# A change to a kernel

A Trainium2 kernel in raw Bass. Each change is traced through the code before it is run; then its result is given, and at the end why.

## The inputs

From the reference program:

~~~python
D_MODEL = 1024
BATCH = 1
SEQ = 256
DEPTH = 2
N_MIXERS = 2
CONV_WIDTH = 31
SSM_GROUP = 16
SSM_GROUPS = D_MODEL // SSM_GROUP
SSM_STATE = 64
DT_MIN = 1e-3
DT_MAX = 1e-1
D_FF_DENSE = 2816
N_EXPERTS = 8
TOP_K = 2
D_FF_EXPERT = 3584
NORM_EPS = 1e-6
N_CONV_LAYERS = (DEPTH + 1) // 2
N_SSM_LAYERS = DEPTH // 2
kernel_name = "hybrid_conformer_s5_moe_adaln"
F32 = jnp.float32
~~~

The reference program's inputs, by name, type and shape:

~~~text
x: float32 [1, 256, 1024]
c: float32 [1, 1024]
mod_w: float32 [2, 1024, 6144]
mod_b: float32 [2, 6144]
norm1_g: float32 [2, 1024]
norm2_g: float32 [2, 1024]
conv_w_pw1: float32 [1, 1024, 2048]
conv_b_pw1: float32 [1, 2048]
conv_w_dw: float32 [1, 31, 1024]
conv_b_dw: float32 [1, 1024]
conv_ln_g: float32 [1, 1024]
conv_ln_b: float32 [1, 1024]
conv_w_pw2: float32 [1, 1024, 1024]
conv_b_pw2: float32 [1, 1024]
ssm_a_re: float32 [1, 64, 64]
ssm_a_im: float32 [1, 64, 64]
ssm_log_dt: float32 [1, 64]
ssm_b_re: float32 [1, 64, 64, 16]
ssm_b_im: float32 [1, 64, 64, 16]
ssm_c_re: float32 [1, 64, 16, 64]
ssm_c_im: float32 [1, 64, 16, 64]
ssm_d: float32 [1, 1024]
ssm_w_glu: float32 [1, 1024, 2048]
ssm_b_glu: float32 [1, 2048]
ffn_w_gate: float32 [1, 1024, 2816]
ffn_w_up: float32 [1, 1024, 2816]
ffn_w_down: float32 [1, 2816, 1024]
moe_w_router: float32 [1, 1024, 8]
moe_b_router: float32 [1, 8]
moe_w_gate: float32 [1, 8, 1024, 3584]
moe_w_up: float32 [1, 8, 1024, 3584]
moe_w_down: float32 [1, 8, 3584, 1024]
final_norm_g: float32 [1024]
~~~

## The kernel

This version passes the check below. Parts that the changes do not touch are left out, as marked.

~~~python
from contextlib import ExitStack
import numpy as np
import concourse.bass as bass
from concourse import mybir
F32 = mybir.dt.float32
F32R = mybir.dt.float32r
I32 = mybir.dt.int32
ACT = mybir.ActivationFunctionType
ALU = mybir.AluOpType
AX = mybir.AxisListType
P = 128
D, T, DEPTH = 1024, 256, 2
KC = D // P
TB = T // P
TAPS = 31
PE_TAPS, POOL_TAPS = 2, 8
S5_TURNS = {2: (0, 1), 4: (2, 3, 4), 6: (5, 6, 7)}
TAP_RING = 4
GROUPS, GC, NS = 64, 16, 64
TILES = GROUPS * NS // P
FD, FE, NE = 2816, 3584, 8
FBLOCKS = FD // 256
EPS = 1e-6
EARLY_SLOTS = 4
SH1, SC1, G1, SH2, SC2, G2 = range(6)
MOD_ORDER = [(0, SC1), (0, SH1), (0, SC2), (0, SH2), (0, G1), (0, G2),
             (1, SC1), (1, SH1), (1, G1), (1, SC2), (1, SH2), (1, G2)]
CONV_MODS, NORM_MODS, FFN_MODS, S5_MODS = 2, 4, 6, 8
FFN_MOD_BLOCKS = (2, 4, 6, 8)
def early_stream():
    mods = [("mod", 2 * k + h) for k in range(len(MOD_ORDER)) for h in range(2)]
    tiles = mods[:2 * CONV_MODS]
    for q in range(4):
        tiles += [("pw1", q), mods[2 * CONV_MODS + q]]
    tiles += mods[2 * NORM_MODS:2 * NORM_MODS + 2] + [("pw2", q) for q in range(2)]
    late = mods[2 * FFN_MODS:2 * S5_MODS]
    for b in range(FBLOCKS):
        tiles.append(("gu", b))
        if b == 0:
            tiles += mods[2 * NORM_MODS + 2:2 * FFN_MODS]
        if b in FFN_MOD_BLOCKS:
            tiles.append(late.pop(0))
        if b:
            tiles.append(("down", b - 1))
    tiles.append(("down", FBLOCKS - 1))
    tiles += mods[2 * S5_MODS:]
    tiles += [("glu", q) for q in range(4)]
    assert not late
    return tiles
STREAM = early_stream()
SHIFT = -len(STREAM) % EARLY_SLOTS
WHERE = {(k, i): n for n, (k, i) in enumerate(STREAM)}
DMAS_OF = {"mod": 1, "pw1": 2, "pw2": 1, "gu": 2, "down": 1, "glu": 2}
def slot_of(n):
    return (n + SHIFT) % EARLY_SLOTS
def arrived_count(n):
    return 16 * sum(DMAS_OF[STREAM[m][0]] for m in range(n + 1) if slot_of(m) == slot_of(n))
def consumed(n):
    kind, i = STREAM[n]
    return {"mod": ("mod_part", i + 1),
            "pw1": ("pair_done", 2 * i + 2), "glu": ("pair_done", KC + 2 * i + 2),
            "pw2": ("pw2_done", 4 * i + 4), "gu": ("gu_done", 2 * i + 2),
            "down": ("down_used", 2 * i + 2)}[kind]
def split_units():
    out = [("pw2", q, h) for q in range(2) for h in range(2)]
    for b in range(FBLOCKS):
        out += [("gu", b, k) for k in range(2)]
        if b:
            out.append(("down", b - 1, 0))
    out.append(("down", FBLOCKS - 1, 0))
    return out + [("glu", q, k) for q in range(4) for k in range(2)]
UNITS = split_units()
UNIT = {x: n for n, x in enumerate(UNITS)}
def unit_used(u):
    kind, i, k = UNITS[u]
    return {"pw2": ("pw2_done", 4 * i + 2 * k + 2), "gu": ("gu_done", 2 * i + k + 1),
            "down": ("down_used", 2 * i + 2), "glu": ("pair_done", KC + 2 * i + k + 1)}[kind]
FT = FE // 512
def expert_halves():
    out = []
    for j in range(FT):
        out += [("G", j, h) for h in range(2)] + [("U", j, h) for h in range(2)]
        if j >= 2:
            out += [("D", j - 2, h) for h in range(2)]
    return out + [("D", j, h) for j in (FT - 2, FT - 1) for h in range(2)]
HALVES = expert_halves()
NH = len(HALVES)
AT = {x: n for n, x in enumerate(HALVES)}
RAW_SLOTS = 14
HI_SLOTS, LO_SLOTS = 3, 2
assert NH % RAW_SLOTS == 0 and NH % HI_SLOTS == 0 and NH % LO_SLOTS == 0
HW = 2048
T_AFTER = {AT[("U", j + 1, 1)]: j for j in range(FT - 1)}
T_AFTER[AT[("D", FT - 3, 1)]] = FT - 1
NCOMB = 2 * TB
COMB_AFTER = {AT[("U", m, 1)]: m for m in range(NCOMB)}
COMB_SLOTS = list(COMB_AFTER)
SEL_T_AFTER = AT[("U", 4, 1)]
GATHER_AFTER = {AT[("D", FT - 3, 1)]: 0, AT[("D", FT - 2, 1)]: 1}
MAX_WIDE = 3
MAX_ITEMS = NE + 1
MAX_ROWS = NE + MAX_WIDE + 1
MAGIC = 1.5 * 2.0 ** 23
LOG2E = 1.4426950408889634
LN2_HI, LN2_LO = 0.693359375, -2.12194440e-4
TWO_PI = [6.28125, 0.0019350051879882812, 3.0199159819567e-7]
EXP_COEF = [1.0 / 5040, 1.0 / 720, 1.0 / 120, 1.0 / 24, 1.0 / 6, 0.5, 1.0]
ROWS = {}
# ... lines 109 to 119 left out
ROW_TILES = [96, 128, TAPS * KC - 128, 112, 96]
def trunk(nc, x, c, mod_w, mod_b, norm1_g, norm2_g, w_pw1, b_pw1, w_dw, b_dw, ln_g, ln_b, w_pw2,
# ... lines 122 to 124 left out
    with ctx:
        BASE = 16512
        def at(name, shape, offset, dtype=F32):
            return nc.alloc_sbuf_tensor_at(name, shape, dtype, offset=BASE + offset)
        def sem(name):
            return ctx.enter_context(nc.semaphore(name))
        KB = 1024
# ... lines 132 to 134 left out
        LOW = 80 * KB
# ... lines 136 to 145 left out
        sq = at("sq", [P, KC, T], LOW + 24 * KB)
        y_hi = at("y_hi", [P, KC, T], LOW + 24 * KB, F32R)
        prod = at("prod", [P, 4, 2, T], LOW + 24 * KB)
        B = 112 * KB
        x_tok = at("x_tok", [P, TB, D], B)
        PAD = T + TAPS - 1
        upad = at("upad", [P, KC, PAD], B + 8 * KB)
        conv = at("conv", [P, KC, T], B + 17 * KB + 512)
# ... lines 154 to 180 left out
        M = 192 * KB
# ... lines 182 to 208 left out
        R = M + 15168
# ... lines 210 to 227 left out
        psum = [ctx.enter_context(nc.psum_tensor(f"bank{n}", [P, 512], F32)) for n in range(8)]
        def col(name, i=0):
            tile, r, _ = ROWS[name]
            return cols[:, tile, r + i:r + i + 1]
        def colv(name, i, n):
            tile, r, _ = ROWS[name]
            return cols[:, tile, r + i:r + i + n]
        def dw(tap, kc):
            r = tap * KC + kc
            return cols[:, 1 + r // P, r % P:r % P + 1]
        def early(n, parts):
            s = slot_of(n)
            return ring[:, s * 4096:(s + 1) * 4096].rearrange("p (k n) -> p k n", k=parts)
        def unit_views(u):
            kind, i, k = UNITS[u]
            s = slot_of(WHERE[(kind, i)])
            hi = ehi[:, u % 2, :]
            if kind == "down":
                w, lo = (t[:, s * 4096:s * 4096 + 2048].rearrange("p (k g n) -> p k g n", k=2, g=2)
                         for t in (ring, ring_lo))
                return w, lo, hi.rearrange("p (k g n) -> p k g n", k=2, g=2)
            w, lo = (t[:, s * 4096:(s + 1) * 4096].rearrange("p (k n) -> p k n", k=KC)
                     for t in (ring, ring_lo))
            if kind == "pw2":
                w, lo = (t[:, :, k * 256:(k + 1) * 256].rearrange("p k (g n) -> p k g n", g=2) for t in (w, lo))
            else:
                w, lo = (t.rearrange("p k (g n) -> p k g n", g=2)[:, :, :, k * P:(k + 1) * P] for t in (w, lo))
            return w, lo, hi.rearrange("p (k g n) -> p k g n", k=KC, g=2)
# ... lines 256 to 269 left out
        conv_ready, mean_sum, cent_ready = sem("conv_ready"), sem("mean_sum"), sem("cent_ready")
# ... lines 271 to 279 left out
        blk_ready, blk_t, blk_c = sem("blk_ready"), sem("blk_t"), sem("blk_c")
# ... lines 281 to 309 left out
        TABLES_AT = [0, 4, 4] + [3] * 8
        NB = 16
        def mod_place(m):
            if m < 2 * FFN_MODS:
                return psum[3 + 3 * (m % 2)], psum[2], modacc[:, m % 2, :].rearrange("p (a n) -> p a n", a=2)
            if m < 2 * S5_MODS:
                return psum[6], psum[7], tmp[:, :, T:2 * T]
            return psum[6], psum[7], modacc_s5[:, :].rearrange("p (a n) -> p a n", a=2)
        def mc(l, v, kc=None):
            a = modc[:, l * 6 + v, :]
            return a if kc is None else a[:, kc:kc + 1]
        CONSUMED = {"mod_part": mod_part, "pair_done": pair_done,
                    "pw2_done": pw2_done, "gu_done": gu_done, "down_used": down_used}
        def tap_adds(q):
            return q // POOL_TAPS * (POOL_TAPS - 1) + max(q % POOL_TAPS, 1)
        DVE_FROM = PE_TAPS + POOL_TAPS
# ... lines 326 to 343 left out
        ROW_NAMES = sorted(ROWS, key=lambda name: name != "c")
        def load_rows(eng, names):
            for name in names:
                tile, r, k = ROWS[name]
                dst = ldt_rows[r:r + k, 0:2] if name == "log_dt" else rows[r:r + k, tile, :]
                eng.dma_start(dst, row_srcs[name]).then_inc(rows_in, 16)
# ... lines 350 to 422 left out
        def _(pool):
# ... lines 424 to 428 left out
            pool.iota(iota_t[:, :], pattern=[[1, T]], base=0, channel_multiplier=0,
                      allow_small_or_imprecise_dtypes=True).then_inc(consts, 1)
            pool.memset(upad[:, :, 0:TAPS - 1], 0.0).then_inc(ones_pad, 1)
            for n in range(2):
                pool.memset(bblk[n][:, :, :], 0.0).then_inc(ones_pad, 1)
            pool.iota(iota_e[:, :], pattern=[[1, NE]], base=0, channel_multiplier=0,
                      allow_small_or_imprecise_dtypes=True).then_inc(consts, 1)
            for q in range(KC * POOL_TAPS):
                n, k = q // POOL_TAPS, q % POOL_TAPS
# ... lines 438 to 448 left out
            pool.wait_ge(y_ready, 2 * KC)
            pool.wait_ge(blk_c, 8)
            own = 1
            for n, i in enumerate(S5_TABLE_ORDER):
# ... lines 453 to 476 left out
            pool.iota(iota_s[:, :], pattern=[[1, P]], base=0, channel_multiplier=0,
                      allow_small_or_imprecise_dtypes=True).then_inc(consts, 1)
            pool.memset(tri[:, :], 1.0).then_inc(pool_own, 1)
            pool.wait_ge(pool_own, own + 1)
# ... lines 481 to 483 left out
        def _(act):
# ... lines 485 to 491 left out
            act.activation(cond[:, :, :], colv("c", 0, KC).unsqueeze(2).broadcast_to([P, KC, 32]),
                           ACT.Silu).then_inc(cond_ready, 1)
            for n in range(4):
                act.wait_ge(x_t, n + 1)
                act.activation(hT[:, 2 * n:2 * n + 2, :], psum[4 + n % 2][:, :].rearrange("p (k t) -> p k t", k=2),
                               ACT.Copy).then_inc(h_ready, 1)
            def squares(src, dst, ready, first):
                for kc in range(KC):
                    act.wait_ge(ready, first(kc))
                    act.activation(dst[:, kc, :], src[:, kc, :], ACT.Square).then_inc(sq_ready, 1)
            def root(k):
                act.wait_ge(var_ready, k + 1)
                act.activation(nrm[:, 1, :], nrm[:, 0, :], ACT.Sqrt).then_inc(std_ready, 1)
            def split_hi(u):
                t = WHERE[UNITS[u][:2]]
                act.wait_ge(arr[slot_of(t)], arrived_count(t))
                if u >= 2:
                    name, count = unit_used(u - 2)
                    act.wait_ge(CONSUMED[name], count)
                w, _, hi = unit_views(u)
                act.activation(hi, w, ACT.Copy).then_inc(ehi_ready, 1)
            def y_split_hi(dst, g, ready, count):
                act.wait_ge(ready, count)
                act.activation(dst[:, 4 * g:4 * g + 4, :], yT[:, 4 * g:4 * g + 4, :], ACT.Copy).then_inc(yhi_ready, 1)
            def shifted(k, func, gain, shift, src, split=False):
                for kc in range(KC):
                    act.wait_ge(raw_ready, k * KC + kc + 1)
                    act.activation(yT[:, kc, :], src[:, kc, :], func, scale=gain(kc),
                                   bias=shift(kc)).then_inc(y_ready, 1)
                    if split and kc % 4 == 3:
                        y_split_hi(y_hi, kc // 4, y_ready, k * KC + kc + 1)
            def mod_copy(m):
                act.wait_ge(mod_part, m + 1)
                bank, _, dst = mod_place(m)
                if m >= 2:
                    act.wait_ge(mod_sum, m - 1)
                act.activation(dst, bank[:, :].rearrange("p (a n) -> p a n", a=2), ACT.Copy).then_inc(mod_acc, 1)
            def mod_vector(k):
                act.wait_ge(mod_sum, 2 * k + 2)
                act.activation(modraw[:, k, :], mod_place(2 * k)[1][:, 0:KC], ACT.Copy).then_inc(mod_raw, 1)
            def s5_copies(ns):
                for n in ns:
                    act.wait_ge(blk_t, n + 1)
                    src = psum[3 + 3 * (n % 2)][:, :].rearrange("p (k s) -> p k s", k=4)
                    dst = (bbT[n // 2] if n < 4 else cT[n // 2 - 2])[:, (n % 2) * 4:(n % 2) * 4 + 4, :]
                    act.activation(dst, src, ACT.Copy).then_inc(blk_c, 1)
            squares(hT, sq, h_ready, lambda kc: kc // 2 + 1)
            root(0)
            act.wait_ge(trig_in, 1)
            act.activation(sp5[:, 11, :], sp5[:, 8, :], ACT.Sin).then_inc(trig, 1)
            act.activation(sp5[:, 12, :], sp5[:, 8, :], ACT.Sin, scale=0.5).then_inc(trig, 1)
            for k in range(CONV_MODS):
                mod_copy(2 * k)
                mod_copy(2 * k + 1)
                mod_vector(k)
            act.wait_ge(modc_ready, 2)
            act.wait_ge(ab_ready, 1)
            shifted(0, ACT.Identity, lambda kc: ab[:, 0, kc:kc + 1], lambda kc: mc(0, SH1, kc), yT)
            def diagonals(n):
                if n >= 2:
                    act.wait_ge(taps_done, n - 1)
                for k in range(PE_TAPS):
                    ins = act.activation(diag[:, n % 2, k, :], ident[:, :], ACT.Copy, scale=dw(k, n))
                ins.then_inc(diag_made, 1)
            def products(n):
                act.wait_ge(pair_used, n + 1)
                for k in range(POOL_TAPS):
                    q = n * POOL_TAPS + k
                    if q >= TAP_RING:
                        act.wait_ge(tapsum_ready, tap_adds(q - TAP_RING))
                    act.activation(tapped[:, q % TAP_RING, :], upad[:, n, PE_TAPS + k:PE_TAPS + k + T],
                                   ACT.Copy, scale=dw(PE_TAPS + k, n)).then_inc(tapped_ready, 1)
            def sigmoids(k0, bias):
                if k0 == 0:
                    act.wait_ge(var_ready, 1)
                    diagonals(0)
                for n in range(KC):
                    act.wait_ge(pair_done, k0 + n + 1)
                    if k0 + n >= 2:
                        act.wait_ge(pair_used, k0 + n - 1)
                    act.activation(tmp[:, n % 2, 0:T], psum[4 + n % 2][:, T:2 * T], ACT.Sigmoid,
                                   bias=bias(n)).then_inc(sig_ready, 1)
                    if k0 == 0 and n % 2:
                        m = 2 * CONV_MODS + n // 2
                        mod_copy(m)
                    if k0 == 0:
                        s5_copies(S5_TURNS.get(n, ()))
                    if k0 == 0 and n + 1 < KC:
                        diagonals(n + 1)
                    if k0 == 0:
                        products(n)
                    if k0 == 0 and n % 4 == 3:
                        mod_vector(m // 2)
                    if k0 and n + 2 < KC:
                        split_hi(UNIT[("glu", 0, 0)] + n + 2)
            sigmoids(0, lambda n: col("b_pw1", KC + n))
            split_hi(0)
            split_hi(1)
            squares(conv, sq, cent_ready, lambda kc: kc + 1)
            root(1)
            mod_copy(2 * NORM_MODS)
            mod_copy(2 * NORM_MODS + 1)
            shifted(1, ACT.Silu, lambda kc: col("ln_g", kc), lambda kc: col("ln_b", kc), conv, split=True)
            mod_vector(NORM_MODS)
            act.activation(cond_late[:, :, :], cond[:, :, :], ACT.Copy).then_inc(cond_ready, 1)
            act.wait_ge(ab_ready, 3)
            for n in range(KC):
                act.wait_ge(pw2_done, n + 1)
                if n >= 2:
                    act.wait_ge(h2_ready, n - 1)
                act.activation(tmp[:, n % 2, 0:T], psum[4 + n % 2][:, 0:T], ACT.Identity,
                               scale=mc(0, G1, n), bias=ab[:, 2, n:n + 1]).then_inc(pw2_tmp, 1)
                if n in (1, 3, 5):
                    split_hi(n // 2 + 2)
            squares(hT, conv, h2_ready, lambda kc: kc + 1)
            split_hi(5)
            root(2)
            mod_copy(2 * NORM_MODS + 2)
            mod_copy(2 * NORM_MODS + 3)
            shifted(2, ACT.Identity, lambda kc: ab[:, 1, kc:kc + 1], lambda kc: mc(0, SH2, kc), yT, split=True)
            mod_vector(NORM_MODS + 1)
            def sin_tables(n):
                act.wait_ge(frac_ready, n + 1)
                act.activation(tabs[:, n, :], tabc[:, n, :], ACT.Sin, scale=6.2831840).then_inc(act_own, 1)
                if n >= 2:
                    act.wait_ge(sin_ready, n - 1)
                act.activation(nrm[:, n % 2, :], tabc[:, n, :], ACT.Sin, scale=3.14159265).then_inc(act_own, 1)
                act.wait_ge(act_own, 2 * n + 2)
                act.activation(tabc[:, n, :], nrm[:, n % 2, :], ACT.Square).then_inc(sin_ready, 1)
            made = 0
            for b in range(FBLOCKS):
                for f in (2 * b, 2 * b + 1):
                    act.wait_ge(gu_done, f + 1)
                    if f >= 2:
                        act.wait_ge(hid_ready, f - 1)
                    act.activation(tmp[:, f % 2, 0:T], psum[4 + f % 2][:, 0:T], ACT.Silu).then_inc(gsil, 1)
                    split_hi(UNIT[("gu", b, f % 2)] + 2)
                    act.wait_ge(hid_ready, f + 1)
                    if f >= 4:
                        act.wait_ge(down_used, f - 3)
                    act.activation(hid_hi[:, f % 4, :], hid[:, f % 4, :], ACT.Copy).then_inc(hidhi_ready, 1)
                if b in FFN_MOD_BLOCKS:
                    m = 2 * FFN_MODS + FFN_MOD_BLOCKS.index(b)
                    mod_copy(m)
                for n in range(TABLES_AT[b]):
                    if 0 < b < FBLOCKS - 1 and n == TABLES_AT[b] - 1:
                        split_hi(UNIT[("down", b - 1, 0)] + 2)
                    sin_tables(made)
                    made += 1
                if b in FFN_MOD_BLOCKS and m % 2:
                    mod_vector(m // 2)
            squares(hT, sq, h3_ready, lambda kc: kc + 1)
            root(3)
            act.wait_ge(ab_ready, 4)
            shifted(3, ACT.Identity, lambda kc: ab[:, 3, kc:kc + 1], lambda kc: mc(1, SH1, kc), yT)
            act.wait_ge(blk_c, 8)
            act.activation(cT_neg[:, :, :], cT[0][:, :, :], ACT.Copy, scale=-1.0).then_inc(cneg_ready, 1)
            kc = 0
            for b in range(NB):
                if b % 2 == 0:
                    mod_copy(2 * S5_MODS + b // 2)
                    if b % 4 == 2:
                        mod_vector(S5_MODS + b // 4)
                for _ in range(2 * (b in (5, 9, 13)) + 2 * (b == NB - 1)):
                    act.wait_ge(ys_pre, kc + 1)
# ... lines 657 to 663 left out
            split_hi(UNIT[("glu", 0, 1)])
            sigmoids(KC, lambda n: col("b_glu", KC + n))
            act.dma_start(wr[:, :, :], w_router[0].rearrange("(k p) e -> p k e", p=P)).then_inc(wr_in, 16)
            act.dma_start(bcol[:, :], b_router.rearrange("a e -> e a")).then_inc(wr_in, 16)
            squares(hT, sq_late, h4_ready, lambda kc: kc + 1)
            root(4)
            for n in range(2):
                act.wait_ge(g2_done, n + 1)
# ... lines 672 to 690 left out
            def y_high(i, h):
                act.wait_ge(yx_ready, i * 2 + (h + 1))
                if h:
                    act.wait_ge(comb_done, i * NCOMB + 2)
                act.activation(yx_hi[:, :], y_exp[:, h * 512:(h + 1) * 512], ACT.Copy).then_inc(yxh_ready, 1)
            with act.Fori(0, narrow) as i:
                for n in range(NH):
# ... lines 698 to 702 left out
                    if n >= 3 and HALVES[n - 3][0] == "U" and HALVES[n - 3][2] == 1:
                        j = HALVES[n - 3][1]
                        act.wait_ge(lo_used, i * NH + (AT[("U", j, 1)] + 1 + LO_SLOTS))
                        act.activation(silu_g[:, :], psum[j % 2][:, :], ACT.Silu).then_inc(s_ready, 1)
                    if n - 3 in T_AFTER:
                        j = T_AFTER[n - 3]
# ... lines 709 to 726 left out
            with act.If(wide > 0):
# ... lines 728 to 731 left out
                with act.Fori(0, wide) as k:
                    i = narrow + k
                    for n in range(NH):
# ... lines 735 to 742 left out
                        if kind == "G" and h:
                            act.wait_ge(lo_used, i * NH + (n - 2 + LO_SLOTS))
                            for g in range(2):
                                act.activation(hw[j % 3][:, 2 * g:2 * g + 2, :],
                                               psum[g][:, :].rearrange("p (c t) -> p c t", c=2), ACT.Silu).then_inc(sw_ready, 1)
                        if kind == "U" and h:
                            act.wait_ge(hw_ready, k * 2 * FT + (2 * j + 2))
# ... lines 750 to 766 left out
        def _(v):
            links = [0]
            def link(ins):
                links[0] += 1
                ins.then_inc(chain, 1)
                v.wait_ge(chain, links[0])
# ... lines 773 to 784 left out
            def q(n):
                return sp5[:, n, :]
            def exponential(o, src, t):
                xx, k, r = t
                link(v.tensor_scalar(q(xx), src, -87.0, 88.7, ALU.max, ALU.min))
                link(v.tensor_scalar(q(k), q(xx), LOG2E, MAGIC, ALU.mult, ALU.add))
                link(v.tensor_scalar(q(k), q(k), MAGIC, None, ALU.subtract))
                link(v.scalar_tensor_tensor(q(r), q(k), -LN2_HI, q(xx), ALU.mult, ALU.add))
                link(v.scalar_tensor_tensor(q(r), q(k), -LN2_LO, q(r), ALU.mult, ALU.add))
                link(v.tensor_scalar(q(xx), q(r), EXP_COEF[0], None, ALU.mult))
                for cf in EXP_COEF[1:]:
                    link(v.scalar_tensor_tensor(q(xx), q(xx), cf, q(r), ALU.add, ALU.mult))
                link(v.tensor_scalar(sp5i[:, :], q(k), 127.0, 2.0 ** 23, ALU.add, ALU.mult))
                link(v.scalar_tensor_tensor(q(o), q(xx), 1.0, sp5i[:, :].bitcast(F32), ALU.add, ALU.mult))
# ... lines 799 to 815 left out
            def variance(k):
                v.wait_ge(sum_ready, k + 1)
                v.tensor_scalar(nrm[:, 0, :], psum[7][:, 0:T], 1.0 / D, EPS, ALU.mult, ALU.add).then_inc(var_ready, 1)
            def rsqrt(k):
                v.wait_ge(std_ready, k + 1)
                link(v.reciprocal(nrm[:, 2, :], nrm[:, 1, :]))
                link(v.tensor_tensor(nrm[:, 1, :], nrm[:, 0, :], nrm[:, 2, :], ALU.mult))
                link(v.scalar_tensor_tensor(nrm[:, 1, :], nrm[:, 1, :], -0.5, nrm[:, 2, :], ALU.mult, ALU.mult))
                link(v.scalar_tensor_tensor(nrm[:, 1, :], nrm[:, 1, :], 1.5, nrm[:, 2, :], ALU.add, ALU.mult))
            def split_lo(u):
                v.wait_ge(ehi_ready, u + 1)
                w, lo, hi = unit_views(u)
                v.tensor_tensor(lo, w, hi.bitcast(F32), ALU.subtract).then_inc(elo_ready, 1)
            def y_split_lo(high, k):
                v.wait_ge(yhi_ready, k + 1)
                g = slice(4 * (k % 2), 4 * (k % 2) + 4)
                v.tensor_tensor(y_lo[:, g, :], yT[:, g, :], high[:, g, :].bitcast(F32), ALU.subtract).then_inc(ylo_ready, 1)
            def scaled(dst, src):
                for kc in range(KC):
                    v.tensor_tensor(dst[:, kc, :], src[:, kc, :], nrm[:, 1, :], ALU.mult).then_inc(raw_ready, 1)
            def mod_bias(k):
                l, m = MOD_ORDER[k]
                v.wait_ge(mod_raw, k + 1)
                v.tensor_tensor(mc(l, m), modraw[:, k, :], colv("mod_b", (l * 6 + m) * KC, KC),
                                ALU.add).then_inc(modc_ready, 1)
                v.wait_ge(modc_ready, k + 1)
            def gain_cols(o, l, m, name):
                v.scalar_tensor_tensor(ab[:, o, :], mc(l, m), 1.0, colv(name, l * KC, KC),
                                       ALU.add, ALU.mult).then_inc(ab_ready, 1)
# ... lines 845 to 864 left out
            link(v.tensor_tensor(q(18), q(1), q(0), ALU.mult))
            mod_bias(0)
            gain_cols(0, 0, SC1, "norm1_g")
            mod_bias(1)
            v.wait_ge(s5_in, 64)
            fr, fi = (q(n).unsqueeze(2).broadcast_to([P, TILES, GC]) for n in (17, 18))
# ... lines 871 to 881 left out
            DVE_STEPS = TAPS - DVE_FROM + 2
            v.wait_ge(ones_pad, 1)
            v.wait_ge(x_t, 4)
            for n in range(KC):
                v.wait_ge(sig_ready, n + 1)
                v.scalar_tensor_tensor(upad[:, n, TAPS - 1:PAD], psum[4 + n % 2][:, 0:T], col("b_pw1", n),
                                       tmp[:, n % 2, 0:T], ALU.add, ALU.mult).then_inc(pair_used, 1)
                v.wait_ge(pair_used, n + 1)
                even, odd = conv[:, n, :], tmp[:, n % 2, T:2 * T]
                for k in range(DVE_FROM, TAPS):
                    o = odd if (k - DVE_FROM) % 2 else even
                    u = upad[:, n, k:k + T]
                    if k == DVE_FROM:
                        ins = v.tensor_scalar(o, u, dw(k, n), col("b_dw", n), ALU.mult, ALU.add)
                    elif k == DVE_FROM + 1:
                        ins = v.tensor_scalar(o, u, dw(k, n), None, ALU.mult)
                    else:
                        v.wait_ge(tap, n * DVE_STEPS + k - DVE_FROM - 1)
                        ins = v.scalar_tensor_tensor(o, u, dw(k, n), o, ALU.mult, ALU.add)
                    ins.then_inc(tap, 1)
                v.wait_ge(taps_done, n + 1)
                v.wait_ge(tap, (n + 1) * DVE_STEPS - 2)
                v.tensor_tensor(even, even, psum[n % 2][:, 0:T], ALU.add).then_inc(tap, 1)
                v.wait_ge(tapsum_ready, (n + 1) * (POOL_TAPS - 1))
                v.tensor_tensor(odd, odd, tapsum[:, n % 2, :], ALU.add).then_inc(tap, 1)
                v.wait_ge(tap, (n + 1) * DVE_STEPS)
                v.tensor_tensor(even, even, odd, ALU.add).then_inc(conv_ready, 1)
            split_lo(0)
            v.wait_ge(mean_sum, 1)
            link(v.tensor_scalar(nrm[:, 2, :], psum[7][:, 0:T], 1.0 / D, None, ALU.mult))
            for kc in range(KC):
                v.tensor_tensor(conv[:, kc, :], conv[:, kc, :], nrm[:, 2, :], ALU.subtract).then_inc(cent_ready, 1)
            split_lo(1)
            variance(1)
            rsqrt(1)
            scaled(conv, conv)
            for g in range(2):
                y_split_lo(y_hi, g)
            for k in range(CONV_MODS, NORM_MODS + 1):
                mod_bias(k)
            gain_cols(1, 0, SC2, "norm2_g")
            v.tensor_tensor(ab[:, 2, :], mc(0, G1), colv("b_pw2", 0, KC), ALU.mult).then_inc(ab_ready, 1)
            for n in range(KC):
                v.wait_ge(pw2_tmp, n + 1)
                v.tensor_tensor(hT[:, n, :], hT[:, n, :], tmp[:, n % 2, 0:T], ALU.add).then_inc(h2_ready, 1)
                if n in (1, 3, 5):
                    split_lo(n // 2 + 2)
            variance(2)
            rsqrt(2)
            scaled(yT, hT)
            for g in range(2):
                y_split_lo(y_hi, 2 + g)
            split_lo(5)
            mod_bias(NORM_MODS + 1)
            made = 0
            for b in range(FBLOCKS):
                for f in (2 * b, 2 * b + 1):
                    v.wait_ge(gsil, f + 1)
                    if f >= 4:
                        v.wait_ge(down_used, f - 3)
                    v.tensor_tensor(hid[:, f % 4, :], psum[4 + f % 2][:, T:2 * T], tmp[:, f % 2, 0:T],
                                    ALU.mult).then_inc(hid_ready, 1)
                    split_lo(UNIT[("gu", b, f % 2)] + 2)
                    v.wait_ge(hidhi_ready, f + 1)
                    v.tensor_tensor(hid_lo[:, f % 4, :], hid[:, f % 4, :], hid_hi[:, f % 4, :].bitcast(F32),
                                    ALU.subtract).then_inc(hidlo_ready, 1)
                for _ in range(TABLES_AT[b]):
                    i = S5_TABLE_ORDER[made]
                    v.wait_ge(rnd_ready, made + 1)
                    link(v.scalar_tensor_tensor(tabc[:, made, :], iota_t[:, :], sp5[:, 13, i:i + 1],
                                                tabs[:, made, :], ALU.mult, ALU.subtract))
                    link(v.scalar_tensor_tensor(tabc[:, made, :], iota_t[:, :], sp5[:, 14, i:i + 1],
# ... lines 954 to 956 left out
                if 0 < b < FBLOCKS - 1:
                    split_lo(UNIT[("down", b - 1, 0)] + 2)
            for k in range(FFN_MODS, S5_MODS):
                mod_bias(k)
            gain_cols(3, 1, SC1, "norm1_g")
            v.wait_ge(down_used, 2 * FBLOCKS)
# ... lines 963 to 1036 left out
            def r(n):
                return rt[:, n, :, :]
            def rb(n, c0):
                return rt[:, n, :, c0:c0 + 1].broadcast_to([P, TB, NE])
# ... lines 1041 to 1111 left out
            def evac_y(i):
                v.wait_ge(lo_used, i * NH + LO_SLOTS)
                for h in range(2):
                    v.tensor_tensor(y_exp[:, h * 512:(h + 1) * 512], psum[4 + h][:, :],
                                    g2_row[:, h * 512:(h + 1) * 512], ALU.mult).then_inc(yx_ready, 1)
            def y_low(i, h):
                v.wait_ge(yxh_ready, i * 2 + (h + 1))
                v.tensor_tensor(yx_lo[:, h * 512:(h + 1) * 512], y_exp[:, h * 512:(h + 1) * 512],
                                yx_hi[:, :].bitcast(F32), ALU.subtract).then_inc(yxl_ready, 1)
            def combined(i, m, bank, done):
                h, tb = m // 2, m % 2
                v.wait_ge(comb_done, i * NCOMB + m + 1)
                a = acc[:, tb, h * 512:(h + 1) * 512]
                v.scalar_tensor_tensor(a, bank[:, :], now[:, 2 + tb:3 + tb], a, ALU.mult, ALU.add).then_inc(done, 1)
# ... lines 1126 to 1219 left out
        def _(pe):
# ... lines 1221 to 1236 left out
            def sums(base, ready, src, done):
                for kc in range(KC):
                    pe.wait_ge(ready, base + kc + 1)
                    ins = mm(psum[7][:, 0:T], ones[:, :], src[:, kc, :], start=kc == 0, stop=kc == KC - 1)
                ins.then_inc(done, 1)
            def split_product(out, u, high, k):
                _, lo, hi = unit_views(u)
                for p in range(3):
                    if p == 2:
                        pe.wait_ge(elo_ready, u + 1)
                    for kc in range(KC):
                        ins = mm(out, (lo if p == 2 else hi)[:, kc, k, :], (y_lo if p == 1 else high)[:, kc, :],
                                 start=p == 0 and kc == 0, stop=p == 2 and kc == KC - 1)
                return ins
            def split_pairs():
                for n in range(KC):
                    u = UNIT[("glu", n // 2, n % 2)]
                    pe.wait_ge(ehi_ready, u + 1)
                    pe.wait_ge(pair_used, KC + n - 1)
                    if n == 0:
                        pe.wait_ge(ylo_ready, 6)
                    for g in range(2):
                        ins = split_product(psum[4 + n % 2][:, g * T:(g + 1) * T], u, z_hi, g)
                    ins.then_inc(pair_done, 1)
            def s5_transposes(ns):
                pe.wait_ge(blk_ready, 8)
                for n in ns:
                    if n >= 2:
                        pe.wait_ge(blk_c, n - 1)
                    src = bblk[n // 2] if n < 4 else cblk[n // 2 - 2]
                    for k in range(4):
                        kc = (n % 2) * 4 + k
                        a = src[:, 4 * kc:4 * kc + 4, :].rearrange("p i c -> p (i c)") if n < 4 else src[:, kc, :]
                        ins = nc.tensor.transpose(psum[3 + 3 * (n % 2)][:, k * P:(k + 1) * P], a, ident[:, :])
                    ins.then_inc(blk_t, 1)
            def pairs():
                for n in range(KC):
                    t = WHERE[("pw1", n // 2)]
                    if n % 2 == 0:
                        pe.wait_ge(arr[slot_of(t)], arrived_count(t))
                    w = early(t, KC)
                    if n >= 2:
                        pe.wait_ge(pair_used, n - 1)
                    for g in range(2):
                        for kc in range(KC):
                            if n == 0:
                                pe.wait_ge(y_ready, kc + 1)
                            o = g * 256 + (n % 2) * P
                            ins = mm(psum[4 + n % 2][:, g * T:(g + 1) * T], w[:, kc, o:o + P], yT[:, kc, :],
                                     start=kc == 0, stop=kc == KC - 1)
                    ins.then_inc(pair_done, 1)
                    m = 2 * CONV_MODS + n // 2
                    if n % 2:
                        pe.wait_ge(blk_c, sum(len(S5_TURNS.get(q, ())) for q in range(n)))
                        mod_partial(m)
                    elif n in S5_TURNS:
                        pe.wait_ge(mod_acc, m)
                        s5_transposes(S5_TURNS[n])
                    if n:
                        taps(n - 1)
                    if n % 2:
                        mod_sums(m)
                taps(KC - 1)
            def taps(n):
                pe.wait_ge(diag_made, n + 1)
                pe.wait_ge(pair_used, n + 1)
                if n < 2:
                    pe.wait_ge(cols_ready, 5)
                else:
                    pe.wait_ge(conv_ready, n - 1)
                for k in range(PE_TAPS):
                    ins = mm(psum[n % 2][:, 0:T], diag[:, n % 2, k, :], upad[:, n, k:k + T],
                             start=k == 0, stop=k == PE_TAPS - 1)
                ins.then_inc(taps_done, 1)
            def mod_partial(m):
                n = WHERE[("mod", m)]
                bank = mod_place(m)[0]
                pe.wait_ge(arr[slot_of(n)], arrived_count(n))
                if m >= 2:
                    pe.wait_ge(mod_acc, m - 1 if 2 <= m < 2 * FFN_MODS else m)
                w, cc = early(n, KC), cond if m < 2 * FFN_MODS else cond_late
                for first in (True, False):
                    for j in range(4):
                        kc = 2 * j + (not first)
                        ins = mm(bank[32 * j:32 * j + 32, :], cc[:, kc, :], w[:, kc, :],
                                 start=first, stop=not first)
                ins.then_inc(mod_part, 1)
            def mod_sums(m):
                _, bank, part = mod_place(m)
                k, h = m // 2, m % 2
                if k and h == 0:
                    pe.wait_ge(mod_raw, k)
                pe.wait_ge(mod_acc, m + 1)
                for o in range(4):
                    ins = mm(bank[:, 4 * h + o:4 * h + o + 1], part[:, o // 2, (o % 2) * P:(o % 2) * P + P],
                             sum_col[:, :], start=True, stop=True)
                ins.then_inc(mod_sum, 1)
            def mod_tiles(first, last):
                mod_partial(first)
                for m in range(first, last):
                    if m + 1 < last:
                        mod_partial(m + 1)
                    mod_sums(m)
            sums(0, sq_ready, sq, sum_ready)
            pe.wait_ge(cond_ready, 1)
            pe.wait_ge(sum_col_ready, 1)
            mod_tiles(0, 2 * CONV_MODS)
            pe.wait_ge(h_ready, 4)
            pairs()
            sums(0, conv_ready, conv, mean_sum)
            pe.wait_ge(cent_ready, 1)
            sums(KC, sq_ready, sq, sum_ready)
            pe.wait_ge(blk_c, 8)
            mod_tiles(2 * NORM_MODS, 2 * NORM_MODS + 2)
            for n in range(KC):
                u = UNIT[("pw2", n // 4, n // 2 % 2)]
                pe.wait_ge(ehi_ready, u + 1)
                if n >= 2:
                    pe.wait_ge(pw2_tmp, n - 1)
                if n == 0:
                    pe.wait_ge(ylo_ready, 2)
                ins = split_product(psum[4 + n % 2][:, 0:T], u, y_hi, n % 2)
                ins.then_inc(pw2_done, 1)
            sums(2 * KC, sq_ready, conv, sum_ready)
            mod_tiles(2 * NORM_MODS + 2, 2 * FFN_MODS)
            def down(b):
                u = UNIT[("down", b, 0)]
                _, lo, hi = unit_views(u)
                pe.wait_ge(elo_ready, u + 1)
                for k in range(2):
                    f = 2 * b + k
                    if f == 0:
                        pe.wait_ge(mod_raw, FFN_MODS)
                    pe.wait_ge(hidlo_ready, f + 1)
                    for n in range(KC):
                        for p in range(3):
                            w = (lo if p == 2 else hi)[:, k, n // 4, (n % 4) * P:(n % 4) * P + P]
                            ins = mm(psum[n // 2][:, (n % 2) * T:(n % 2) * T + T], w,
                                     (hid_lo if p == 1 else hid_hi)[:, f % 4, :],
                                     start=f == 0 and n % 2 == 0 and p == 0,
                                     stop=f == 2 * FBLOCKS - 1 and p == 2, skip_group_check=True)
                    ins.then_inc(down_used, 1)
            for b in range(FBLOCKS):
                for k in range(2):
# ... lines 1381 to 1389 left out
                    ins.then_inc(gu_done, 1)
                if b in FFN_MOD_BLOCKS:
                    m = 2 * FFN_MODS + FFN_MOD_BLOCKS.index(b)
                    pe.wait_ge(cond_ready, 2)
                    pe.wait_ge(var_ready, 3)
                    mod_partial(m)
                if b:
                    down(b - 1)
                if b in FFN_MOD_BLOCKS:
                    mod_sums(m)
            down(FBLOCKS - 1)
            pe.wait_ge(mod_raw, S5_MODS)
            sums(3 * KC, sq_ready, sq, sum_ready)
            def b_products(b):
                m, qq = b // 4, b % 4
                if b >= 2:
                    pe.wait_ge(bu_used, b - 1)
                for k in range(2):
                    kc = 2 * m + k
                    pe.wait_ge(y_ready, 3 * KC + kc + 1)
                    rows_q = slice(32 * qq, 32 * qq + 32)
                    for c2 in range(2):
                        ins = mm(psum[(b % 2) * 2 + c2][:, k * T:(k + 1) * T], bbT[c2][rows_q, kc, :],
                                 yT[rows_q, kc, :], start=True, stop=True)
                ins.then_inc(bu_done, 1)
            def c_products(b):
# ... lines 1416 to 1441 left out
            def token_major(n):
                if n >= 4:
                    pe.wait_ge(tok_c, n - 3)
                src, tb, h = (hT if n < 4 else yT), (n // 2) % 2, n % 2
                for k in range(4):
                    ins = nc.tensor.transpose(psum[n % 4][:, k * P:(k + 1) * P],
                                              src[:, 4 * h + k, tb * P:(tb + 1) * P], ident[:, :])
                ins.then_inc(tok_t, 1)
# ... lines 1450 to 1484 left out
            mm(psum[6][:, 256:256 + NE], ones[:, :], rt[:, 2, 0, :], start=True, stop=False)
            mm(psum[6][:, 256:256 + NE], ones[:, :], rt[:, 2, 1, :], start=False, stop=True).then_inc(rank_done, 1)
            def gather(k, g, bank=psum[7]):
                pe.wait_ge(sel_ready, k)
                for c4 in range(4):
                    kc = 4 * g + c4
                    for tb in range(TB):
                        ins = mm(bank[:, c4 * P:(c4 + 1) * P], y_tok[:, tb, kc * P:(kc + 1) * P], sel[:, tb, :],
                                 start=tb == 0, stop=tb == TB - 1)
                ins.then_inc(gath_done, 1)
# ... lines 1495 to 1528 left out
            def combine(i, m, bank):
                h, tb = m // 2, m % 2
                if tb == 0:
                    pe.wait_ge(yxl_ready, i * 2 + (h + 1))
                mm(bank[:, :], selT[:, tb * P:(tb + 1) * P], yx_hi[:, :], start=True, stop=False)
                mm(bank[:, :], selT[:, tb * P:(tb + 1) * P], yx_lo[:, h * 512:(h + 1) * 512],
                   start=False, stop=True).then_inc(comb_done, 1)
            with pe.Fori(0, narrow) as i:
                for n in range(NH):
# ... lines 1538 to 1623 left out
_INS = ["x", "c", "mod_w", "mod_b", "norm1_g", "norm2_g", "conv_w_pw1", "conv_b_pw1", "conv_w_dw",
# ... lines 1625 to 1628 left out
def kernel(**inputs):
# ... lines 1630 to 1635 left out
    for name in _INS:
        a = _np.ascontiguousarray(inputs[name])
        arrays[f"in_{name}_dram"] = a
        args.append(nc.dram_tensor(f"in_{name}_dram", a.shape, _mybir.dt.from_np(a.dtype),
                                   kind="ExternalInput").ap())
    o = nc.dram_tensor("out_dram", (1, T, D), F32, kind="ExternalOutput").ap()
# ... lines 1642 to 1645 left out
~~~

## The check

Each version is built for the chip and then run in the instruction-level simulator with its race detector on. The run must end, and the outputs must be finite and agree with the reference within bounds. A version can fail by a data race, a semaphore race, a deadlock, NaN or inf, wrong values, a read of memory that it has not written, or a refusal by the build. The simulator fills memory that was never written with NaN and refuses most reads of bytes that still belong to an earlier tile.

## Change 1, to the kernel above

~~~diff
--- before.py
+++ after.py
@@ -25,19 +25,19 @@
 SH1, SC1, G1, SH2, SC2, G2 = range(6)
 MOD_ORDER = [(0, SC1), (0, SH1), (0, SC2), (0, SH2), (0, G1), (0, G2),
              (1, SC1), (1, SH1), (1, G1), (1, SC2), (1, SH2), (1, G2)]
-CONV_MODS, NORM_MODS, FFN_MODS, S5_MODS = 2, 4, 6, 8
-FFN_MOD_BLOCKS = (2, 4, 6, 8)
+CONV_MODS, NORM_MODS, GATE_MODS, FFN_MODS, S5_MODS = 2, 4, 6, 7, 8
+FFN_MOD_BLOCKS = (3, 6)
 def early_stream():
     mods = [("mod", 2 * k + h) for k in range(len(MOD_ORDER)) for h in range(2)]
     tiles = mods[:2 * CONV_MODS]
     for q in range(4):
         tiles += [("pw1", q), mods[2 * CONV_MODS + q]]
-    tiles += mods[2 * NORM_MODS:2 * NORM_MODS + 2] + [("pw2", q) for q in range(2)]
+    tiles += mods[2 * NORM_MODS:2 * GATE_MODS] + [("pw2", q) for q in range(2)]
     late = mods[2 * FFN_MODS:2 * S5_MODS]
     for b in range(FBLOCKS):
         tiles.append(("gu", b))
         if b == 0:
-            tiles += mods[2 * NORM_MODS + 2:2 * FFN_MODS]
+            tiles += mods[2 * GATE_MODS:2 * FFN_MODS]
         if b in FFN_MOD_BLOCKS:
             tiles.append(late.pop(0))
         if b:
@@ -513,8 +513,8 @@
             def y_split_hi(dst, g, ready, count):
                 act.wait_ge(ready, count)
                 act.activation(dst[:, 4 * g:4 * g + 4, :], yT[:, 4 * g:4 * g + 4, :], ACT.Copy).then_inc(yhi_ready, 1)
-            def shifted(k, func, gain, shift, src, split=False):
-                for kc in range(KC):
+            def shifted(k, func, gain, shift, src, split=False, kcs=range(KC)):
+                for kc in kcs:
                     act.wait_ge(raw_ready, k * KC + kc + 1)
                     act.activation(yT[:, kc, :], src[:, kc, :], func, scale=gain(kc),
                                    bias=shift(kc)).then_inc(y_ready, 1)
@@ -591,8 +591,12 @@
             root(1)
             mod_copy(2 * NORM_MODS)
             mod_copy(2 * NORM_MODS + 1)
-            shifted(1, ACT.Silu, lambda kc: col("ln_g", kc), lambda kc: col("ln_b", kc), conv, split=True)
+            shifted(1, ACT.Silu, lambda kc: col("ln_g", kc), lambda kc: col("ln_b", kc), conv, True, range(4))
             mod_vector(NORM_MODS)
+            mod_copy(2 * NORM_MODS + 2)
+            shifted(1, ACT.Silu, lambda kc: col("ln_g", kc), lambda kc: col("ln_b", kc), conv, True, range(4, KC))
+            mod_copy(2 * NORM_MODS + 3)
+            mod_vector(NORM_MODS + 1)
             act.activation(cond_late[:, :, :], cond[:, :, :], ACT.Copy).then_inc(cond_ready, 1)
             act.wait_ge(ab_ready, 3)
             for n in range(KC):
@@ -606,10 +610,10 @@
             squares(hT, conv, h2_ready, lambda kc: kc + 1)
             split_hi(5)
             root(2)
-            mod_copy(2 * NORM_MODS + 2)
-            mod_copy(2 * NORM_MODS + 3)
+            mod_copy(2 * GATE_MODS)
+            mod_copy(2 * GATE_MODS + 1)
             shifted(2, ACT.Identity, lambda kc: ab[:, 1, kc:kc + 1], lambda kc: mc(0, SH2, kc), yT, split=True)
-            mod_vector(NORM_MODS + 1)
+            mod_vector(GATE_MODS)
             def sin_tables(n):
                 act.wait_ge(frac_ready, n + 1)
                 act.activation(tabs[:, n, :], tabc[:, n, :], ACT.Sin, scale=6.2831840).then_inc(act_own, 1)
@@ -932,7 +936,8 @@
             for g in range(2):
                 y_split_lo(y_hi, 2 + g)
             split_lo(5)
-            mod_bias(NORM_MODS + 1)
+            for k in (NORM_MODS + 1, GATE_MODS):
+                mod_bias(k)
             made = 0
             for b in range(FBLOCKS):
                 for f in (2 * b, 2 * b + 1):
@@ -1347,7 +1352,7 @@
             pe.wait_ge(cent_ready, 1)
             sums(KC, sq_ready, sq, sum_ready)
             pe.wait_ge(blk_c, 8)
-            mod_tiles(2 * NORM_MODS, 2 * NORM_MODS + 2)
+            mod_tiles(2 * NORM_MODS, 2 * GATE_MODS)
             for n in range(KC):
                 u = UNIT[("pw2", n // 4, n // 2 % 2)]
                 pe.wait_ge(ehi_ready, u + 1)
@@ -1358,7 +1363,7 @@
                 ins = split_product(psum[4 + n % 2][:, 0:T], u, y_hi, n % 2)
                 ins.then_inc(pw2_done, 1)
             sums(2 * KC, sq_ready, conv, sum_ready)
-            mod_tiles(2 * NORM_MODS + 2, 2 * FFN_MODS)
+            mod_tiles(2 * GATE_MODS, 2 * FFN_MODS)
             def down(b):
                 u = UNIT[("down", b, 0)]
                 _, lo, hi = unit_views(u)
~~~

### Trace

1. Hunks in order.
 - Constants: adds `GATE_MODS = 6`; `FFN_MODS` goes 6→7; `FFN_MOD_BLOCKS` goes to `(3, 6)`. This reaches `mod_place`, `mod_partial`, `down` and the `late` list.
 - `early_stream`: four mod tiles (8..11) now precede `pw2`; mods 12, 13 follow `gu 0`. Touches ring slots and the `arr` counts.
 - `shifted`: gains `kcs`; touches `yT`, `y_ready`, `yhi_ready`.
 - ACT after `root(1)`: `shifted(1)` in two halves, with `mod_copy` 10 and 11 and `mod_vector(5)` added; touches `modacc`, `mod_acc`, `mod_raw`.
 - ACT after `root(2)`: copies 12, 13 and `mod_vector(6)`.
 - DVE: `mod_bias` 5 and 6 after `split_lo(5)`.
 - PE: `mod_tiles(8, 12)` before pw2, `mod_tiles(12, 14)` after `sums(2 * KC, ...)`. Banks 3, 6, 2.

2. Constants and the build asserts. `late = mods[14:16]` holds two tiles and two blocks pop them, so `assert not late` holds. The stream has 24 mod, 4 pw1, 2 pw2, 11 gu, 11 down and 4 glu tiles: 56. `SHIFT = -56 % 4 = 0`, as before.

3. Banks for the moved mods. `mod_place(12)` and `(13)` now give banks 3 and 6, sums in bank 2, copies in `modacc`. Does `down` overwrite banks 2 or 3 too early? At `f == 0` it has `pe.wait_ge(mod_raw, FFN_MODS)`, now 7, which `mod_vector(6)` supplies after copies 12 and 13. Closed by that wait. Mods 14 and 15 use bank 6, bank 7 and `tmp[:, :, T:2 * T]`; bank 7 is guarded by `pe.wait_ge(var_ready, 3)`.

4. Single buffering of `tmp` for mods 14 and 15. `mod_copy(15)` waits only for `mod_sum` 14, which is not yet mod 14's sums. It also waits for `mod_part` 16. `mod_partial(15)` is issued at b = 6, after `mod_sums(14)` at b = 3, and the Trainium skill's TensorE page states that matmuls start and complete in program order. The reads of `tmp` are therefore over. `mod_partial(14)` waits for `mod_acc` 14, met by copies 0..13. Closed.

5. The split of `shifted(1)`. The first half runs kc 0..3 and fires `y_split_hi` at kc 3 with `y_ready` count 12; the second fires at kc 7 with 16. The increments keep their order and total. The positional `True` lands on `split` and the range on `kcs`. Closed.

6. Interleaving inside `mod_tiles(8, 12)`: partial 8, partial 9, sums 8, partial 10, sums 9, partial 11, sums 10, sums 11. Partial 10 waits for `mod_acc` 9 (copy 8). Sums 9 waits for `mod_acc` 10 (copy 9). `mod_vector(4)` waits for `mod_sum` 10, met by sums 9. Partial 11 waits for `mod_acc` 10. Sums 10 waits for `mod_raw` 5 (`mod_vector(4)`) and `mod_acc` 11 (copy 10). Sums 11 waits for `mod_acc` 12 (copy 11), and `mod_vector(5)` follows. Taken alone, this chain has no cycle.

7. Bias order on DVE. `mod_bias(4)` waits for `mod_raw` 5; biases 5 and 6 wait for 6 and 7, met in order by ACT. `gain_cols(3, 1, SC1)` needs vector 6, done before the FFN; `range(FFN_MODS, S5_MODS)` covers vector 7. Every vector gets exactly one bias. Closed.

8. Ring slots around pw2. The new stream indices are: 0..3 mods 0..3; 4 pw1 0, 5 mod 4, 6 pw1 1, 7 mod 5, 8 pw1 2, 9 mod 6, 10 pw1 3, 11 mod 7; 12..15 mods 8..11; 16 pw2 0; 17 pw2 1; 18 gu 0; 19, 20 mods 12, 13. With four slots, index 16 takes slot 0 and index 17 takes slot 1. Their previous holders are index 12 (mod 8) and index 13 (mod 9). By `consumed`, slot 0 is released by `("mod_part", 9)` and slot 1 by `("mod_part", 10)`.
 In the old stream pw2 0 was index 14, slot 2, after pw1 3, released by `("pair_done", 8)`. pw2 1 was index 15, slot 3, after mod 7, released by `("mod_part", 8)`. Both releases came from work finished in `pairs()`.

9. Who needs pw2, and when? ACT, right after `sigmoids(0, ...)`, runs `split_hi(0)` and `split_hi(1)`, then `squares(conv, sq, cent_ready, ...)`, `root(1)` and `mod_copy(8)`. The diff leaves the two `split_hi` calls there. Units 0 and 1 are both `("pw2", 0, h)`, so `t = 16` and both run `act.wait_ge(arr[slot_of(t)], arrived_count(t))`. Slot 0 then holds indices 0 (1 DMA), 4 (2), 8 (2), 12 (1) and 16 (1), so the wait is for `arr[0]` >= 16·7 = 112. Without the load of index 16, `arr[0]` stops at 96.

10. Can index 16 be loaded before ACT passes that wait? The issuing lines of the early ring are left out; `consumed(n)` gives the release condition for refilling a slot, here `mod_part` 9. `mod_part` reaches 9 in `mod_partial(8)`, the first instruction group of `mod_tiles(8, 12)`. In front of it on PE stand `sums(0, conv_ready, conv, mean_sum)`, `pe.wait_ge(cent_ready, 1)` and `sums(KC, sq_ready, sq, sum_ready)`. The latter waits for `sq_ready` 9..16. Those increments come from `squares(conv, sq, ...)` on ACT, which is behind `split_hi(0)`.
 So ACT waits for tile 16, tile 16 waits for `mod_part` 9, PE's `mod_partial(8)` waits for `sq_ready` 9, and `sq_ready` 9 waits for ACT.

11. Could DVE break the ring? Its first statement after the conv loop is `split_lo(0)`, with `v.wait_ge(ehi_ready, 1)`. That increment is made by the stuck `split_hi(0)`. DVE therefore never reaches the centring, `cent_ready` stays 0, and PE stops even earlier, at `pe.wait_ge(cent_ready, 1)`. The second path closes the same cycle.

12. Could the loader be free of that gate? Refilling slot 0 before `mod_partial(8)` reads mod 8 would overwrite unread weights, and the printed `consumed` table exists to prevent that. No printed line supplies `mod_part` 9 from elsewhere: its only printed increment is `ins.then_inc(mod_part, 1)`.

13. Weighing. The banks, `tmp` and the mod counts close. The ring order does not: two extra mod tiles push pw2 behind slots that mods 8 and 9 release, while the pw2 splits stay ahead of the squares which those mods wait for. The cycle depends on counts and program order, so it is met on every schedule. The forecast is a deadlock after the conv stage, with ACT at `split_hi(0)`, DVE at `split_lo(0)` and PE at `cent_ready`. The one reservation is the unprinted loader, which could at most turn this into a race.

Verdict before the run: it deadlocks (chance of passing: 4 in 100).

### Result

The version deadlocked.

~~~text
DeadlockException: Deadlock detected!
simulate(): machine quiescent with 29 timeline(s) still parked — deadlock:
  core 0 I-1459: parked on SemWait { wait: SyncWait { sync_type: semaphore, id: 106, ant_name: Some("arr0"), wait_mode: sem_ge_imm, wait_value: Some(112), wait_reg: None }, receive_overhead_ns: 8 }
  core 0 I-203: parked on SemWait { wait: SyncWait { sync_type: semaphore, id: 118, ant_name: Some("mod_part"), wait_mode: sem_ge_imm, wait_value: Some(9), wait_reg: None }, receive_overhead_ns: 0 }
  core 0 I-3461: parked on SemWait { wait: SyncWait { sync_type: semaphore, id: 145, ant_name: Some("ehi_ready"), wait_mode: sem_ge_imm, wait_value: Some(1), wait_reg: None }, receive_overhead_ns: 7 }
[cut]
~~~

## Trying a fix

Steps 8 to 11 found it: ACT is parked on `arr0` 112 in `split_hi(0)`, DVE on `ehi_ready` 1, and `mod_part` 9, likely the loader's wait, never comes; the list is cut. Both pw2 tiles must precede mods 10 and 11, taking slots that `pairs()` frees.

~~~diff
--- before.py
+++ after.py
@@ -33,5 +33,6 @@
     for q in range(4):
         tiles += [("pw1", q), mods[2 * CONV_MODS + q]]
-    tiles += mods[2 * NORM_MODS:2 * GATE_MODS] + [("pw2", q) for q in range(2)]
+    tiles += mods[2 * NORM_MODS:2 * NORM_MODS + 2] + [("pw2", q) for q in range(2)]
+    tiles += mods[2 * NORM_MODS + 2:2 * GATE_MODS]
     late = mods[2 * FFN_MODS:2 * S5_MODS]
     for b in range(FBLOCKS):
~~~

pw2 returns to indices 14 and 15, released by `pair_done` 8 and `mod_part` 8. Mods 10 and 11 take 16 and 17, released by `mod_part` 9 and 10, which PE reaches before it needs them. `gu` 0 at 18 needs `pw2_done` 4, met before `split_hi(4)`. Later releases also precede their users. The residual risk is the unprinted loader and memory that `ring_lo` may share, since `gu` 1 now uses slot 1. Chance of passing: 86 in 100.

The patched version passed the check.

The passing run bears the order out, though the patched version was not run on a chip. The patch cures the fault and keeps the change's work order. It gives up early refills for mods 10 and 11, which now wait for `mod_part` 9 and 10. "Both pw2 tiles must precede" is too strong: `split_hi(0)` and `split_hi(1)` read only pw2 0; `split_hi(2)` comes after the squares. The loader's wait was a guess, marked likely.

## Why change 1 failed

The rule comes from the code: an in-order engine may not wait for a refill whose release follows its own later work. Before the change, pw2 0 had index 14 in slot 2, whose previous tile PE used up inside `pairs()`, ahead of the centring and the squares. A chip would hang too: the waits are unsatisfiable, a cause of hangs that the Trainium skill's page on debugging hangs lists.

The trace in hindsight. Steps 8 to 11 decided it, and their slots, counts and paths on ACT and DVE recount correctly. Step 4 has one false phrase: "waits only for `mod_sum` 14"; `mod_copy(15)` also waits for `mod_part` 16, as its next sentence says, so its close stands. Step 12 inferred the loader's gate from `consumed`, as its lines are left out; the parked wait bears that inference out, and with it removes the reservation in step 13. Step 7's "Every vector gets exactly one bias" is shown by printed lines for 0 to 7; 8 to 11 rest on left-out lines.

To carry over. When tiles are inserted into a shared ring stream, recompute which earlier tile each later load displaces, and check that the release of that tile does not depend, directly or through other engines, on work that the engine waiting for the load does only after that wait.
